# A change to a kernel

A Trainium2 kernel in raw Bass. Each change is traced through the code before it is run; then its result is given, and at the end why.

## The inputs

From the reference program:

~~~python
D_MODEL = 1024
BATCH = 1
SEQ = 512
DEPTH = 1
POOL_WINDOWS = (2, 4, 8, 16)
N_POOL_GROUPS = len(POOL_WINDOWS)
POOL_WIDTH = D_MODEL
POOL_GROUP = POOL_WIDTH // N_POOL_GROUPS
HEAD_DIM = 64
N_Q_HEADS = D_MODEL // HEAD_DIM
N_KV_HEADS = 2
GQA_GROUP = N_Q_HEADS // N_KV_HEADS
WINDOW = 128
BLOCK = 128
ROPE_DIM = HEAD_DIM // 4
ROPE_THETA = 500000.0
Q_WIDTH = N_Q_HEADS * HEAD_DIM
KV_WIDTH = N_KV_HEADS * HEAD_DIM
D_FF = 2816
CONV_WIDTH = 3
EPS = 1e-6
IN_WIDTH = POOL_WIDTH + Q_WIDTH + 2 * KV_WIDTH + 2 * D_MODEL
N_META = 16
GRID_W = 64
DN_HEADS = 4
DN_HEAD_DIM = 128
DN_WIDTH = DN_HEADS * DN_HEAD_DIM
DN_CHUNK = 64
CONV_W = 5
AT_Q_HEADS = 8
AT_KV_HEADS = 2
AT_HEAD_DIM = 64
AT_WIDTH = AT_Q_HEADS * AT_HEAD_DIM
AT_KV_WIDTH = AT_KV_HEADS * AT_HEAD_DIM
Q_BLOCK = 128
ROPE_THETA_2 = 10000.0
ROPE_AXIS_DIM = AT_HEAD_DIM // 2
D_FF_2 = 4 * D_MODEL
MIX_WIDTH = DN_WIDTH + AT_WIDTH
IN_COLS = 4 * DN_WIDTH + 4 * DN_HEADS + AT_WIDTH + 2 * AT_KV_WIDTH
def setup_inputs(seed=0):
    out = dict(first_inputs(seed))
    for name, value in second_inputs(seed + 1).items():
        if name != "x":
            out[name + "_2"] = value
    return out
def setup_inputs(seed=0):
    import zlib
    import numpy as np
    out = dict(_drawn_inputs(seed))
    spreads = {}
    factors = {'q_norm': 8.0,
     'k_norm': 8.0,
     'sinks': 53.69,
     'conv_b': 3.098,
     'dn_out_norm_2': 11.736,
     'q_norm_2': 24.29,
     'k_norm_2': 24.654,
     'norm_mix_pre_2': 2.869,
     'norm_mix_post_2': 4.116,
     'norm_mlp_pre_2': 15.132,
     'norm_mlp_post_2': 57.929}
    for name, (base, spread) in spreads.items():
        noise = np.random.default_rng([zlib.crc32(name.encode()), seed]).standard_normal(out[name].shape)
        drawn = base * np.exp(spread * noise) if base else spread * noise
        out[name] = __import__('jax').numpy.asarray(drawn.astype(out[name].dtype))
    for name, factor in factors.items():
        out[name] = (out[name] * factor).astype(out[name].dtype)
    return out
~~~

## The kernel

This version passes the check below. Parts that the changes do not touch are left out, as marked.

~~~python
from contextlib import ExitStack
import concourse.bass as bass
import numpy as np
from concourse import mybir
P = 128
F32 = mybir.dt.float32
F32R = mybir.dt.float32r
I32 = mybir.dt.int32
ALU = mybir.AluOpType
ACT = mybir.ActivationFunctionType
AX = mybir.AxisListType.X
T = 512
META = 16
L = META + T
HALF = L // 2
D = 1024
KT = D // P
# ... lines 18 to 23 left out
U_POOLIN = 0
U_KV = U_POOLIN + 8
U_Q = U_KV + 2
U_PM = U_Q + 8
U_GATE = U_PM + 2
# ... lines 29 to 43 left out
NV = 0
# ... lines 45 to 56 left out
def constants():
# ... lines 58 to 81 left out
    ang = np.zeros((P, L), np.float32)
# ... lines 83 to 86 left out
def wait(eng, sem, value):
    if isinstance(value, int) and value <= 0:
        return
    eng.wait_ge(sem, value)
# ... lines 91 to 96 left out
    def settle(self):
        self.eng.wait_ge(self.sem, self.base + self.n)
def build(nc, w_stream, w_ba, x_t, vec, cst, cst1, cst2, pos, out):
    ctx = ExitStack()
    with ctx:
# ... lines 102 to 105 left out
        ps = ctx.enter_context(nc.psum_tensor("ps", [P, 8, 512], F32))
        raw = [sb(f"raw{i}", [P, 8, P]) for i in range(2)]
        w_hi = [sb(f"w_hi{i}", [P, 8, P], F32R) for i in range(4)]
        w_lo = [sb(f"w_lo{i}", [P, 8, P], F32R) for i in range(4)]
        xT = sb("xT", [P, KT, L])
# ... lines 111 to 114 left out
        h_hi5, h_lo5 = (h[:].rearrange("p a b -> p (a b)")[:, 0:KT * T].rearrange("p (a b) -> p a b", b=T) for h in (h_hi, h_lo))
# ... lines 116 to 121 left out
        V = sb("V", [P, NV])
        ones = sb("ones", [P, P])
        AC = 23700
# ... lines 125 to 127 left out
        def vcol(name, i=0):
            return V[:, VOFF[name] + i:VOFF[name] + i + 1]
        class Area:
            def __init__(self, at=0):
                self.at = at
            def __call__(self, *shape):
                n = int(np.prod(shape))
# ... lines 135 to 139 left out
                if len(shape) == 3:
                    a = a.rearrange("p (a b c) -> p a b c", b=shape[1], c=shape[2])
                return a
# ... lines 143 to 148 stand in the diff
        mid = ar.at
        rope_c, rope_s = ar(T), ar(T)
        W0, W1 = ar(2, L), ar(2, L)
# ... lines 152 to 154 left out
        ang, nrd, ab = t1, t2, rinv
        posi = rs[:, 0, :].bitcast(I32)
        posf = rs[:, 1, :]
# ... lines 158 to 162 left out
        band = sb("band", [P, 256 + 64 + 1])
        cnt16 = band[:, 256:320]
        invf = band[:, 320:321]
# ... lines 166 to 168 left out
        n_rs = arena[:, AC - 5 * L:AC - 4 * L]
        n_ri = arena[:, AC - 6 * L:AC - 5 * L]
# ... lines 171 to 174 left out
        DQ, DK, DV = ar(4, L), ar(4, L), ar(4, L)
# ... lines 176 to 225 left out
        split_done = [sem(f"split_done{i}") for i in range(4)]
        unit_done = [sem(f"unit_done{i}") for i in range(4)]
        names = (
            "x_loaded0 x_loaded1 v_loaded c_loaded misc_loaded c2_loaded ba_loaded out_done "
# ... lines 230 to 236 stand in the diff
            "f_done x_pool t2_read k2_side k2_sqrt k2_dve kb2_done kb2_ready v2_turned v2_ready "
            "s2_ready mx2_ready e2_ready p2_ready pT2_ready pT2_copied o2_done o2_read att_hi att_ready "
            "pads_ready c_act dn_dve dn_c dn_sq dn_ss dn_sqrt dn_ready "
# ... lines 240 to 245 left out
        S = {n: sem(n) for n in names}
        ks_done, r_done, vn_done, vn_ready, s_done, st_ready, o_done, od_ready, kdt_ready = (
            [sem(f"{n}{d}") for d in range(2)] for n in
            ("ks_done", "r_done", "vn_done", "vn_ready", "s_done", "st_ready", "o_done", "od_ready", "kdt_ready"))
        def rounds(u, i=0):
            return u // 4 + i + 1
# ... lines 252 to 258 stand in the diff
            for i in range(min(first, n)):
                body(i)
            if n > first:
# ... lines 262 to 269 left out
        def q32(b):
            return slice(32 * b, 32 * b + 32)
        def half(d, second):
# ... lines 273 to 278 stand in the diff
        LEV_DVE = {"diag": 4, "N": 5, "AL": 6, "BE": 7, "Y": 15, "Y5": 16, "Y6": 20}
        def lev_pe(name, g):
            return LEV_PE[name] + g * (2 if name in ("Y5", "X5") else 1)
# ... lines 282 to 288 left out
        REAL = slice(META, L)
# ... lines 290 to 292 left out
        def _(sp):
            sp.dma_start(xT[:, 0:4, :], x_t[:, 0:4, :]).then_inc(S["x_loaded0"], 16)
            def load(i):
                for j in range(4):
                    if j >= 2:
                        sp.wait_ge(split_done[j - 2], i + 1)
                    elif not isinstance(i, int) or i > 0:
                        sp.wait_ge(split_done[j + 2], i)
                    sp.dma_start(raw[j % 2][:].rearrange("p a b -> p (a b)"),
                                 w_stream[ds(4 * i + j), :, :].rearrange("a p n -> p (a n)")
                                 ).then_inc(raw_ready[j % 2], 16)
# ... lines 304 to 310 stand in the diff
                    sp.dma_start(band[:], cst1).then_inc(S["misc_loaded"], 16)
                    sp.dma_start(posi, pos).then_inc(S["misc_loaded"], 16)
            N_FIRST = -(-U_AT2 // 4)
            rep(sp, N_FIRST, load)
            sp.wait_ge(S["h_ready"], 32)
            sp.dma_start(arena[:, p4 + 2 * L + 640:p4 + 4 * L + 640], cst2).then_inc(S["c2_loaded"], 16)
            sp.dma_start(wba32, w_ba).then_inc(S["ba_loaded"], 16)
            with sp.Fori(N_FIRST, N_UNITS // 4, 1) as i:
                load(i)
            for f in range(KT):
                if f % 2:
                    sp.wait_ge(S["x_ready"], 24 + f // 2 + 1)
                else:
                    sp.wait_ge(S["x_pool"], f // 2 + 1)
                sp.dma_start(out[:, f, :], xT[:, f, REAL]).then_inc(S["out_done"], 16)
            sp.wait_ge(S["out_done"], 16 * KT)
        @block.gpsimd
        def _(pool):
            def split(i):
                for j in range(4):
                    pool.wait_ge(raw_ready[j % 2], 16 * (2 * i + j // 2 + 1))
                    if not isinstance(i, int) or i > 0:
                        pool.wait_ge(unit_done[j], i)
                    pool.nop(nofuse=True)
                    pool.wait_ge(S["ones_ready"], 1)
                    pool.tensor_scalar(w_hi[j][:], raw[j % 2][:], 1.0, 1.0, ALU.mult, ALU.mult).then_inc(S["pool_step"], 1)
                    pool.wait_ge(S["pool_step"], 4 * i + j + 1)
                    pool.tensor_tensor(w_lo[j][:], raw[j % 2][:], w_hi[j][:], ALU.subtract).then_inc(split_done[j], 1)
# ... lines 339 to 370 left out
            for n, c, src in ((0, 0, BE), (1, 32, BE), (2, 0, AL), (3, 32, AL)):
                pool.wait_ge(S["x11_pool"], n + 1)
                m0 = 0 if n < 2 else 16
                pool.tensor_copy(X11[q32(n), :, c:c + 32], src[q32(n), m0:m0 + 16, :]).then_inc(S["x11_pool"], 1)
# ... lines 375 to 383 left out
            for st in range(NB):
                for d in range(2):
                    blk = blk_at(st, d)
                    wait(pool, s_done[d], 2 * st)
# ... lines 388 to 395 left out
            for f in range(0, KT, 2):
                pool.wait_ge(S["f2_ready"], f + 2)
                pool.tensor_tensor(xT[:, f, REAL], xT[:, f, REAL], arena[:, f * T:(f + 1) * T], ALU.add).then_inc(S["x_pool"], 1)
        @block.scalar
        def _(act):
            step = Steps(act, S["act_step"])
            def a(o, i, f, **kw):
                return nc.scalar.activation(o, i, f, **kw)
            def square(n, f, src, cols):
                wait(act, S["sq_used"], 8 * n + f - 1)
                a(n_sq[:, f % 2, 0:cols], src, ACT.Square).then_inc(S["sq_ready"], 1)
            def inverse_root(src, tmp, dst, scale, bias, done):
                step(a(tmp, src, ACT.Ln, scale=scale, bias=bias))
                step.settle()
                a(dst, tmp, ACT.Exp, scale=-0.5).then_inc(done, 1)
# ... lines 411 to 418 stand in the diff
            def first(x):
                return x[:, 0:T]
            def high(n, cols):
                dst = h_hi if cols.start == 0 else h_hi5
# ... lines 423 to 443 stand in the diff
                    act.wait_ge(S["rope_ready"], 4)
                a(sqb[:, t % 2, :], ps[:, n % 2, :], ACT.Square)
                a(qgb[:, t % 2, :], ps[:, n % 2, :], ACT.Copy, scale=gain).then_inc(S["tile_read"], 1)
            def qk_root(t):
                act.wait_ge(S["qk_side"], t + 1)
# ... lines 449 to 460 stand in the diff
                    a(vtok.rearrange("p a b -> p (a b)"), ps[:, 7, :], ACT.Copy).then_inc(S["v_ready"], 1)
                if t > 1:
                    qk_root(t - 1)
            qk_root(8)
# ... lines 465 to 473 stand in the diff
                    act.wait_ge(S["win_ready"], 4)
                if i < 8:
                    a(GA[:, i, :], ps[:, i % 2, :], ACT.Tanh, scale=0.5, bias=vcol("b_gate", 8 + i)).then_inc(S["tile_read"], 1)
                else:
                    wait(act, S["gp_done"], i - 9)
                    a(tg[:, i % 2, :], ps[:, i % 2, :], ACT.Tanh, scale=0.5, bias=vcol("b_gate", i - 8)).then_inc(S["tile_read"], 1)
# ... lines 480 to 486 stand in the diff
                b = 16 * (n % 2)
                for m in range(4):
                    a(s[:, m, :], s[:, m, :], ACT.Exp, bias=small[:, b + m:b + m + 1], accum_out=small[:, b + 8 + m:b + 9 + m])
                a(small[:, b + 12:b + 16], small[:, b + 4:b + 8], ACT.Exp).then_inc(S["exp_ready"], 1)
            def turned(n):
                act.wait_ge(S["pT_ready"], n + 1)
                wait(act, S["pv_done"], n)
                if n >= 4:
# ... lines 495 to 500 stand in the diff
                if n < 14:
                    exps(n + 2)
                    gate(n + 2)
            high(1, REAL)
            log_set()
            for f in range(KT - 1):
                act.wait_ge(S["x_ready"], f + 1)
                square(1, f, xT[:, f, REAL], T)
            product(act, U_OUT + 7)
            for f in range(KT):
                if f == 2:
                    act.wait_ge(S["x_ready"], KT)
                    square(1, KT - 1, xT[:, KT - 1, REAL], T)
                a(h_hi5[:, f, :], xT[:, f, REAL], ACT.Copy, scale=vcol("ffn_norm", f)).then_inc(S["hi_ready"], 1)
            root(1, ps[:, 7, :], first)
            def up(i):
                for h in range(2):
                    j = 2 * i + h
                    for e, dst in ((0, cg), (1, cv)):
                        q = 2 * h + e
                        act.wait_ge(S["up_scaled"], 4 * i + q + 1)
                        if isinstance(i, int):
                            wait(act, S["m1_ready"], j - 1)
                        else:
                            act.wait_ge(S["m1_ready"], 2 * i + (h - 1))
                        a(dst[:, h, :], ps[:, q, :], ACT.Identity, scale=V[:, ds(j + VOFF["conv_w"] + 2 * 2 * FT + e * FT)],
                          bias=V[:, ds(j + VOFF["conv_b"] + e * FT)]).then_inc(S["up_act"], 1)
# ... lines 528 to 530 left out
            def m_high(src, ready, tiles):
                def body(i):
                    act.wait_ge(S[ready], 4 if isinstance(i, int) and i == 0 else tiles)
                    for j in range(4):
                        k = 4 * i + j
                        if not isinstance(i, int) or i > 0:
                            act.wait_ge(unit_done[(us + j) % 4], ring_before(us, j, i))
                        a(g_hi[:, j, :], src[:, ds(k), :].rearrange("p a b -> p (a b)"), ACT.Copy).then_inc(S["ms_hi"], 1)
# ... lines 539 to 547 left out
            for j in range(2):
                act.wait_ge(unit_done[(us + j) % 4], ring_before(us, j, 5))
# ... lines 550 to 562 left out
            def k2_in(t, n, u, gain):
                product(act, u)
                wait(act, S["k2_side"], t - 1)
                if t == 1:
                    act.wait_ge(S["ba_split"], 3)
                wait(act, S["k2_dve"], t - 1)
                a(flat(sq2[t % 2]), two(n), ACT.Square)
                a(flat(val2[t % 2]), two(n), ACT.Copy, scale=gain).then_inc(S["t2_read"], 1)
# ... lines 571 to 751 left out
            def up2(i):
                for q in range(4):
                    act.wait_ge(S["relu_ready"], 4 * i + q + 1)
                    a(M2[:, ds(4 * i + q), :].rearrange("p a b -> p (a b)"), rb[:, q, :], ACT.Square).then_inc(S["m2_ready"], 1)
# ... lines 756 to 766 left out
        def _(pe):
            mm = nc.tensor.matmul
            def unit(u, i, work):
                pe.wait_ge(split_done[u % 4], rounds(u, i))
                last = work(w_hi[u % 4], w_lo[u % 4])
                last.then_inc(unit_done[u % 4], 1)
            def tile(u, i, dst, pieces=None):
                a_hi, a_lo = (h_hi, h_lo) if pieces else (h_hi5, h_lo5)
                def work(hi, lo):
                    for k in range(KT):
                        for n, (w, h) in enumerate(((hi, a_hi), (hi, a_lo), (lo, a_hi))):
                            for p, cols in enumerate(pieces or (slice(0, T),)):
                                last = mm(dst[p], w[:, k, :], h[:, k, cols], start=(k == 0 and n == 0),
                                          stop=(k == KT - 1 and n == 2))
                    return last
                unit(u, i, work)
            def tile_pair(u, n, dst, pieces=None, order=range(KT), ready=None):
                a_hi, a_lo = (h_hi, h_lo) if pieces else (h_hi5, h_lo5)
                for e in range(2):
                    pe.wait_ge(split_done[(u + e) % 4], rounds(u + e))
                for c, k in enumerate(order):
                    if ready:
                        pe.wait_ge(*ready(k))
                    else:
                        pe.wait_ge(S["h_ready"], parts_before(n) + k + 1)
                    for e in range(2):
                        hi, lo = w_hi[(u + e) % 4], w_lo[(u + e) % 4]
                        for m, (w, h) in enumerate(((hi, a_hi), (hi, a_lo), (lo, a_hi))):
                            for p, cols in enumerate(pieces or (slice(0, T),)):
                                last = mm(dst[e][p], w[:, k, :], h[:, k, cols], start=(c == 0 and m == 0),
                                          stop=(c == KT - 1 and m == 2))
                        if c == KT - 1:
                            last.then_inc(unit_done[(u + e) % 4], 1)
            def tile_group(u, n, count):
                for e in range(count):
                    pe.wait_ge(split_done[(u + e) % 4], rounds(u + e))
                for k in range(KT):
                    pe.wait_ge(S["h_ready"], parts_before(n) + k + 1)
                    for e in range(count):
                        hi, lo = w_hi[(u + e) % 4], w_lo[(u + e) % 4]
                        for m, (w, h) in enumerate(((hi, h_hi5), (hi, h_lo5), (lo, h_hi5))):
                            last = mm(ps[:, e, :], w[:, k, :], h[:, k, :], start=(k == 0 and m == 0), stop=(k == KT - 1 and m == 2))
                        if k == KT - 1:
                            last.then_inc(unit_done[(u + e) % 4], 1)
            def squares(n, f, dst, cols):
                pe.wait_ge(S["sq_ready"], 8 * n + f + 1)
                for p, c in enumerate(cols):
                    last = mm(dst[p], ones[:], n_sq[:, f % 2, c], start=(f == 0), stop=(f == KT - 1))
                last.then_inc(S["sq_used"], 1)
            def sum_all(n):
                pe.wait_ge(S["sq_used"], 8 * (n + 1))
# ... lines 818 to 843 stand in the diff
                    pe.wait_ge(S["tile_read"], 10)
# ... lines 845 to 852 stand in the diff
                pe.wait_ge(S["pg_ready"], 2 * k + 2)
                def work(hi, lo):
                    for g in range(2):
# ... lines 856 to 877 stand in the diff
                c = slice((blk - 1) * P, (blk + 1) * P) if blk else slice(0, P)
                for m in range(2):
                    o = 256 * m + (0 if blk else P)
                    for par in range(2):
                        K = KA if g == par else KB
                        r = slice(64 * par, 64 * par + 64)
                        last = mm(ps[:, 2 + par, o:256 * m + 256], Q[r, 4 * g + 2 * half + m, blk * P:(blk + 1) * P], K[r, c],
                                  start=True, stop=True)
                last.then_inc(S["s_ready"], 1)
            def turn(n):
                blk = n // 4
                pe.wait_ge(S["p_ready"], n + 1)
                wait(pe, S["pT_copied"], n)
# ... lines 891 to 895 left out
            def values(n):
                blk, g, half = n // 4, n // 2 % 2, n % 2
                pe.wait_ge(S["pT_copied"], n + 1)
                wait(pe, S["o_read"], n // 2 - 1)
                kbs = range(0 if blk else 1, 2)
                for kb in kbs:
                    for par in range(2):
                        last = mm(ps[64 * par:64 * par + 64, 6 + n // 2 % 2, 256 * half:256 * half + 256],
# ... lines 904 to 911 stand in the diff
                    scores(n + 2)
                values(n)
                if n < 14:
                    gate(n + 2)
            pe.wait_ge(S["o_read"], 8)
            pe.wait_ge(S["tile_read"], 34)
            tile_pair(U_OUT, 1, [[ps[:, 0, :]], [ps[:, 1, :]]])
# ... lines 919 to 922 left out
            def up(i):
                for q in range(4):
                    if isinstance(i, int) and q < 2:
                        if q == 0:
                            tile_pair(U_UP, 2, [[ps[:, 0, :]], [ps[:, 1, :]]])
                            sum_all(1)
                        continue
                    if isinstance(i, int):
                        wait(pe, S["up_read"], 4 * i + q - 3)
# ... lines 932 to 953 left out
            def down_last(u0, j0, n, beside=None):
                for e in range(2):
                    pe.wait_ge(split_done[(u0 + e) % 4], rounds(u0 + e))
                pe.wait_ge(S["ms_ready"], n)
                for f in range(KT):
                    for e in range(2):
                        hi, lo = w_hi[(u0 + e) % 4], w_lo[(u0 + e) % 4]
# ... lines 961 to 963 left out
                        if f == KT - 1 and e == 0:
                            last.then_inc(unit_done[u0 % 4], 1)
# ... lines 966 to 969 left out
                pe.nop(nofuse=True).then_inc(unit_done[(u0 + 1) % 4], 1)
# ... lines 971 to 978 left out
            def wide(n, u):
                wait(pe, S["t2_read"], n - 1)
# ... lines 981 to 1258 left out
            for f in range(1, KT):
                if f > 1:
                    wait(pe, S["sq_ready"], 24 + f - 1)
# ... lines 1262 to 1286 left out
        def _(dve):
            v = nc.vector
            step = Steps(dve, S["dve_step"])
            def parts(n, cols, normal, count=KT):
                w = cols.stop - cols.start
                hi, lo = (h_hi, h_lo) if cols.start == 0 else (h_hi5, h_lo5)
                def low(f):
                    dve.wait_ge(S["hi_ready"], parts_before(n) + f + 1)
                    v.tensor_tensor(lo[:, f, :], n_h[:, f % 2, 0:w], hi[:, f, :], ALU.subtract).then_inc(S["h_ready"], 1)
                for f in range(count):
                    if f >= 2:
                        dve.wait_ge(S["h_ready"], parts_before(n) + f - 1)
                    normal(f, n_h[:, f % 2, 0:w])
                    if f:
                        low(f - 1)
                low(count - 1)
            def gained(name, cols):
                w = cols.stop - cols.start
                def normal(f, dst):
                    v.scalar_tensor_tensor(out=dst, in0=xT[:, f, cols], scalar=vcol(name, f), in1=n_ri[:, 0:w],
                                           op0=ALU.mult, op1=ALU.mult).then_inc(S["hn_ready"], 1)
# ... lines 1308 to 1342 stand in the diff
                wait(dve, S["win_ready"], g)
                src, d = u2, 1
                for n in range(g + 1):
                    dst = (W0, W1)[n % 2]
                    lo = 2 * d - 1
                    step(v.tensor_tensor(dst[:, :, lo:L], src[:, :, lo:L], src[:, :, lo - d:L - d], ALU.add))
                    step.settle()
                    src, d = dst, 2 * d
                other = W1 if src is W0 else W0
                cnt = cnt16[:, 16 * g:16 * g + 16].unsqueeze(1).to_broadcast([P, 2, 16])
                step(v.tensor_tensor(other[:, :, 0:16], src[:, :, META:META + 16], cnt, ALU.mult))
                step.settle()
                step(v.tensor_tensor(u2[:, :, META:META + 16], other[:, :, 0:16], u2[:, :, META:META + 16], ALU.subtract))
                v.scalar_tensor_tensor(out=u2[:, :, META + 16:L], in0=src[:, :, META + 16:L], scalar=1.0 / d,
                                       in1=u2[:, :, META + 16:L], op0=ALU.mult, op1=ALU.subtract).then_inc(S["win_ready"], 1)
            def window_parts(g):
                dve.wait_ge(S["win_ready"], g + 1)
                if g >= 2:
                    product(dve, U_PM)
                s = slice(2 * (g % 2), 2 * (g % 2) + 2)
                x = U[:, 2 * g:2 * g + 2, REAL]
                step(v.tensor_copy(g_hi[:, s, :], x))
                step.settle()
                v.tensor_tensor(g_lo[:, s, :], x, g_hi[:, s, :], ALU.subtract).then_inc(S["pg_ready"], 1)
            def qk(t):
                out_ = KA if t == 0 else Q[:, t - 1, :]
                dve.wait_ge(S["tile_read"], (9 if t == 0 else t + 10))
                if t == 0:
                    dve.wait_ge(S["rope_ready"], 4)
                wait(dve, S["qk_dve"], t)
                step(v.stream_shuffle(t2, qgb[:, t % 2, :], ROT1))
                step(v.tensor_tensor(t1, qgb[:, t % 2, :], rope_c, ALU.mult))
                step.settle()
                step(v.tensor_tensor(t2, t2, rope_s, ALU.mult))
                step.settle()
                step(v.tensor_tensor(t1, t1, t2, ALU.add))
                step.settle()
                dve.wait_ge(S["qk_sqrt"], t + 1)
# ... lines 1381 to 1394 stand in the diff
                s = sm[n % 2][:, :, lo:256]
                dve.wait_ge(S["s_ready"], n + 1)
                wait(dve, S["pT_ready"], n - 1)
                m = band[:, lo:256].unsqueeze(1).to_broadcast([P, 4, 256 - lo])
                v.tensor_tensor(s, ps[:, 2:4, :].rearrange("p a (b c) -> p (a b) c", c=256)[:, :, lo:256], m, ALU.add
# ... lines 1400 to 1404 left out
                hs = V[:, s0:s0 + 8].rearrange("p (a b) -> p a b", b=4)[:, :, 2 * (n % 2):2 * (n % 2) + 2]
# ... lines 1406 to 1411 left out
                v.tensor_tensor(four(4), four(0), hs, ALU.add).then_inc(S["mx_ready"], 1)
            def normalise(n):
                b = 16 * (n % 2)
                lo = 0 if n >= 4 else P
                s = sm[n % 2][:, :, lo:256]
                dve.wait_ge(S["exp_ready"], n + 1)
                den = small[:, b + 8:b + 12]
                step(v.tensor_tensor(den, den, small[:, b + 12:b + 16], ALU.add))
# ... lines 1420 to 1422 left out
                v.tensor_tensor(s, s, den.unsqueeze(2).to_broadcast([P, 4, 256 - lo]), ALU.mult).then_inc(S["p_ready"], 1)
            def gate_pool(i):
                dve.wait_ge(S["tile_read"], 26 + i + 1)
                dve.wait_ge(S["pm_read"], 8)
                v.scalar_tensor_tensor(out=U[:, i, REAL], in0=tg[:, i % 2, :], scalar=1.0, in1=U[:, i, REAL],
                                       op0=ALU.add, op1=ALU.mult).then_inc(S["gp_done"], 1)
            def attn_out(n):
                blk, g = n // 4, n // 2 % 2
                dve.wait_ge(S["pv_done"], n + 1)
                dve.wait_ge(S["tile_read"], 18 + 4 * g + 4)
                ga = GA[:, 4 * g:4 * g + 4, blk * P:(blk + 1) * P]
                v.scalar_tensor_tensor(out=ga, in0=ga, scalar=1.0, in1=ps[:, 6 + n // 2 % 2, :].rearrange("p (a b) -> p a b", b=P),
                                       op0=ALU.add, op1=ALU.mult).then_inc(S["o_read"], 1)
            masked_max(0)
# ... lines 1437 to 1442 stand in the diff
                    normalise(n + 1)
                if n == 5:
                    attn_out(3)
                if n % 2 and n != 3:
                    attn_out(n)
                if 7 <= n < 15:
                    gate_pool(n - 7)
            def mixed(f, dst):
                if f == 0:
                    dve.wait_ge(S["gp_done"], 8)
                    dve.wait_ge(S["o_read"], 8)
                    dve.wait_ge(S["tile_read"], 34)
                v.scalar_tensor_tensor(out=dst, in0=GA[:, f, :], scalar=0.5, in1=U[:, f, REAL], op0=ALU.mult, op1=ALU.add
                                       ).then_inc(S["hn_ready"], 1)
            parts(1, REAL, mixed)
            def add_squares(n, f):
                if f == 0:
                    return
                dve.wait_ge(S["sq_ready"], 8 * n + f + 1)
                if f > 1:
# ... lines 1463 to 1472 stand in the diff
                if f:
                    add_squares(1, f - 1)
            for f in range(KT):
                low_of("ffn_norm", 2, f)
# ... lines 1477 to 1479 left out
            def up(i):
                for h in range(2):
                    j = 2 * i + h
                    for e, dst in ((0, cg), (1, cv)):
                        q = 2 * h + e
                        w = VOFF["conv_w"] + e * FT
                        if h == 0 and e == 0:
                            product(dve, U_UP, i)
                            v.tensor_tensor(ps[:, 0, :], ps[:, 0, :], n_ri[:, 0:T], ALU.mult).then_inc(S["up_scaled"], 1)
                        if q < 3:
                            product(dve, U_UP + q + 1, i)
                            v.tensor_tensor(ps[:, q + 1, :], ps[:, q + 1, :], n_ri[:, 0:T], ALU.mult).then_inc(S["up_scaled"], 1)
                        dve.wait_ge(S["up_act"], 4 * i + q + 1)
                        v.scalar_tensor_tensor(out=dst[:, h, 1:T], in0=ps[:, q, 0:T - 1], scalar=V[:, ds(j + (w + 2 * FT))],
                                               in1=dst[:, h, 1:T], op0=ALU.mult, op1=ALU.add).then_inc(S["dve_up"], 1)
                        dve.wait_ge(S["dve_up"], 4 * i + q + 1)
                        v.scalar_tensor_tensor(out=dst[:, h, 2:T], in0=ps[:, q, 0:T - 2], scalar=V[:, ds(j + w)],
                                               in1=dst[:, h, 2:T], op0=ALU.mult, op1=ALU.add).then_inc(S["up_read"], 1)
# ... lines 1498 to 1502 left out
            def m_low(src, n0, j, i):
                dve.wait_ge(S["ms_hi"], n0 + 4 * i + j + 1)
                v.tensor_tensor(g_lo[:, j, :], src[:, ds(4 * i + j), :].rearrange("p a b -> p (a b)"), g_hi[:, j, :],
                                ALU.subtract).then_inc(S["ms_ready"], 1)
# ... lines 1507 to 1517 left out
            for f in range(KT):
                dve.wait_ge(S["f_done"], f + 1)
                v.tensor_tensor(xT[:, f, REAL], xT[:, f, REAL], ps[:, f, :], ALU.add).then_inc(S["x_ready"], 1)
# ... lines 1521 to 1529 left out
            v.tensor_tensor(wba_lo[:, :, 0:16], wba32, wba_hi[:, :, 0:16], ALU.subtract).then_inc(S["ba_split"], 1)
# ... lines 1531 to 1533 left out
            for t in range(5):
                dve.wait_ge(S["t2_read"], 1 if t == 0 else t + 2)
                wait(dve, S["k2_dve"], t)
# ... lines 1537 to 1621 left out
            def conv_norm(d):
                dst = (DQ if d < 4 else DK)[:, d % 4, :]
# ... lines 1624 to 1656 left out
            for n in range(NB):
                for d in range(2):
                    sp = 3 - blk_at(n, d)
# ... lines 1660 to 1672 left out
            kk = ps[0:META, 0, 0:64].rearrange("p (a b) -> p a b", b=META)
# ... lines 1674 to 1844 left out
def kernel(**inputs):
    import concourse.bacc as _bacc
    from concourse.bass_utils import run_bass_kernel_spmd as _run
    I = {k: np.asarray(v) for k, v in inputs.items()}
# ... lines 1849 to 1865 left out
    vec = np.ascontiguousarray(np.concatenate([
# ... lines 1867 to 1881 left out
~~~

## The check

Each version is built for the chip and then run in the instruction-level simulator with its race detector on. The run must end, and the outputs must be finite and agree with the reference within bounds. A version can fail by a data race, a semaphore race, a deadlock, NaN or inf, wrong values, a read of memory that it has not written, or a refusal by the build. The simulator fills memory that was never written with NaN and refuses most reads of bytes that still belong to an earlier tile. The race detector takes semaphore waits and drains, with what follows from them, as order. Queue order serves between TensorE's matmuls and transposes, except in the row-tile case below; on another engine it does not order a compute instruction's write after an earlier compute instruction's read, whatever the distance. It also counts as data races, when nothing orders them, two engines on one PSUM bank and 32-partition quadrant, reads included; two matmuls from different row tiles of one tiling mode into one bank and quadrant; and two Pool instructions in which different Q7 cores both read or both write the same 16 partitions, the cores being counted from each operand's start partition. A wait on an engine's compute instruction covers its earlier compute instructions. Most reads of SBUF or PSUM bytes last written under another tensor's name are refused, padding included.

## Change 1, to the kernel above

~~~diff
--- before.py
+++ after.py
@@ -143,6 +143,7 @@
         ar = Area()
         U = ar(8, L)
         Q = ar(8, T)
+        SQ = Q
         KA, KB = ar(T), ar(T)
         vtok = ar(NB, P)
         small = ar(64)
@@ -230,7 +231,7 @@
             "pool_step act_step dve_step "
             "sq_ready sq_used sum_done rs_ready "
             "hn_ready hi_ready h_ready x_ready ones_ready "
-            "tile_read rope_ready qk_side qk_sqrt qk_dve kb_done kb_ready v_turned v_ready "
+            "in_scaled tile_read rope_ready qk_side qk_sqrt qk_dve kb_done kb_ready v_turned v_ready "
             "win_ready pg_ready pm_read gp_done "
             "s_ready s_read mx_ready exp_ready p_ready pT_ready pT_copied pv_done o_read "
             "up_scaled up_act dve_up up_read silu_ready m1_ready relu_ready m2_ready ms_hi ms_ready f2_ready "
@@ -252,7 +253,7 @@
         def parts_before(n):
             return 8 * n - (4 if n > 4 else 0)
         def normed_before(n):
-            return parts_before(n) - (8 if n > 2 else 0)
+            return parts_before(n) - (16 if n > 2 else 8)
         def product(eng, u, i=0):
             eng.wait_ge(unit_done[u % 4], rounds(u, i))
         def rep(eng, n, body, first=1):
@@ -273,6 +274,7 @@
             return slice(64, 128) if bool(d) != bool(second) else slice(0, 64)
         def pair(d, p):
             return (2 * p + 1, 2 * p) if d else (2 * p, 2 * p + 1)
+        SUMMED = (0, 1, 3, 4)
         LEVELS = [(0, 8), (1, 0)]
         LEV_PE = {"P5": 1, "Y5": 3, "X5": 4, "P6": 7, "Y6": 9}
         LEV_ACT = {"P5": 1, "Y5": 3, "X5": 5, "P6": 11, "Y6": 13}
@@ -304,7 +306,6 @@
                     if isinstance(i, int) and i == 0:
                         if j == 0:
                             sp.dma_start(xT[:, 4:8, :], x_t[:, 4:8, :]).then_inc(S["x_loaded1"], 16)
-                            sp.dma_start(V[:], vec).then_inc(S["v_loaded"], 16)
                         if j == 1:
                             sp.dma_start(C[:], cst).then_inc(S["c_loaded"], 16)
                 if isinstance(i, int) and i == 0:
@@ -411,8 +412,8 @@
             def log_set():
                 act.preload_act_table_set("natural_log_exp_and_others")
             def root(n, src, w):
-                if n in (1, 3, 4):
-                    act.wait_ge(S["sum_done"], (n + 2) // 2)
+                if n in SUMMED:
+                    act.wait_ge(S["sum_done"], SUMMED.index(n) + 1)
                 else:
                     act.wait_ge(S["sq_used"], 8 * (n + 1))
                 inverse_root(src, w(n_rs), w(n_ri), 1.0 / D, vcol("eps"), S["rs_ready"])
@@ -423,21 +424,21 @@
                 for f in range(KT):
                     act.wait_ge(S["hn_ready"], normed_before(n) + f + 1)
                     a(dst[:, f, :], n_h[:, f % 2, 0:cols.stop - cols.start], ACT.Copy).then_inc(S["hi_ready"], 1)
+            act.dma_start(V[:], vec).then_inc(S["v_loaded"], 16)
             log_set()
-            for f in range(KT):
-                act.wait_ge(S["x_loaded0" if f < 4 else "x_loaded1"], 16)
-                square(0, f, xT[:, f, REAL], T)
-            act.wait_ge(S["v_loaded"], 16)
+            for p in range(2):
+                act.wait_ge(S[f"x_loaded{p}"], 16)
+                act.wait_ge(S["v_loaded"], 16)
+                for f in range(4 * p, 4 * p + 4):
+                    a(h_hi5[:, f, :], xT[:, f, REAL], ACT.Copy, scale=vcol("attn_norm", f)).then_inc(S["hi_ready"], 1)
+                for f in range(4 * p, 4 * p + 4):
+                    a(SQ[:, f, :], xT[:, f, REAL], ACT.Square).then_inc(S["sq_ready"], 1)
             root(0, ps[:, 7, :], first)
-            high(0, REAL)
             act.wait_ge(S["rope_ready"], 2)
             a(rope_s, nrd, ACT.Sin).then_inc(S["rope_ready"], 1)
             a(rope_c, ab, ACT.Sin, scale=-1.0, bias=vcol("half_pi")).then_inc(S["rope_ready"], 1)
-            for f in range(8):
-                product(act, U_POOLIN + f)
-                a(U[:, f, REAL], ps[:, f % 2, :], ACT.Copy).then_inc(S["tile_read"], 1)
             def qk_in(t, n, u, gain):
-                product(act, u)
+                act.wait_ge(S["in_scaled"], t + 1 if t == 0 else t + 2)
                 wait(act, S["qk_side"], t - 1)
                 wait(act, S["qk_dve"], t - 1)
                 if t == 0:
@@ -449,12 +450,13 @@
                 inverse_root(ps[:, 2 + t % 2, :], rs[:, t % 2, :], rs[:, t % 2, :], 1.0 / 64, vcol("eps"), S["qk_sqrt"])
             log_set()
             qk_in(0, 8, U_KV, vcol("k_norm"))
-            product(act, U_KV + 1)
+            act.wait_ge(S["in_scaled"], 2)
             a(vT, ps[:, 1, :], ACT.Copy).then_inc(S["tile_read"], 1)
-            qk_root(0)
             for t in range(1, 9):
                 qk_in(t, 9 + t, U_Q + t - 1, vcol("q_norm"))
                 if t == 1:
+                    qk_root(0)
+                if t == 3:
                     act.wait_ge(S["kb_done"], 1)
                     a(KB, ps[:, 6, :], ACT.Copy).then_inc(S["kb_ready"], 1)
                     act.wait_ge(S["v_turned"], 1)
@@ -465,9 +467,9 @@
             def pooled_out(k):
                 product(act, U_PM + k)
                 for j in range(4):
-                    a(U[:, 4 * k + j, REAL], ps[:, 2 + j, :], ACT.Copy, scale=vcol("pool_scale", 4 * k + j)).then_inc(S["pm_read"], 1)
+                    a(U[:, 4 * k + j, REAL], ps[:, 4 + j, :], ACT.Copy, scale=vcol("pool_scale", 4 * k + j)).then_inc(S["pm_read"], 1)
             def gate(i):
-                product(act, U_GATE + i)
+                act.wait_ge(S["in_scaled"], 10 + i + 1)
                 if i == 0:
                     act.wait_ge(S["qk_dve"], 9)
                     act.wait_ge(S["v_turned"], 1)
@@ -480,7 +482,6 @@
             gate(0)
             pooled_out(0)
             gate(1)
-            pooled_out(1)
             def exps(n):
                 s = sm[n % 2] if n >= 4 else sm[n % 2][:, :, P:2 * P]
                 act.wait_ge(S["mx_ready"], n + 1)
@@ -495,6 +496,7 @@
                     a(pT[:, 0, :], ps[:, 4, :], ACT.Copy)
                 a(pT[:, 1, :], ps[:, 5, :], ACT.Copy).then_inc(S["pT_copied"], 1)
             exps(0)
+            pooled_out(1)
             exps(1)
             for n in range(16):
                 turned(n)
@@ -818,26 +820,36 @@
                 mm(ps[:, 7, :], ones[:], n_rs[:, 0:T], start=True, stop=True).then_inc(S["sum_done"], 1)
             ALL = [slice(0, T)]
             pe.wait_ge(S["ones_ready"], 1)
-            for f in range(KT):
-                squares(0, f, [ps[:, 7, :]], ALL)
-            tile_pair(U_POOLIN, 0, [[ps[:, 0, :]], [ps[:, 1, :]]])
+            def first_tile(dst):
+                hi, lo = w_hi[U_POOLIN % 4], w_lo[U_POOLIN % 4]
+                pe.wait_ge(S["pool_step"], 1)
+                for k in range(KT):
+                    pe.wait_ge(S["h_ready"], k + 1)
+                    mm(dst, hi[:, k, :], h_hi5[:, k, :], start=(k == 0), stop=False)
+                    mm(dst, hi[:, k, :], h_lo5[:, k, :], start=False, stop=False)
+                pe.wait_ge(split_done[U_POOLIN % 4], 1)
+                for k in range(KT):
+                    last = mm(dst, lo[:, k, :], h_hi5[:, k, :], start=False, stop=(k == KT - 1))
+                last.then_inc(unit_done[U_POOLIN % 4], 1)
+            first_tile(ps[:, 0, :])
+            tile(U_POOLIN + 1, 0, [ps[:, 1, :]])
+            sum_all(0)
             for f in range(2, 8):
-                wait(pe, S["tile_read"], f - 1)
-                tile(U_POOLIN + f, 0, [ps[:, f % 2, :]])
+                wait(pe, S["tile_read"], f - 3)
+                tile(U_POOLIN + f, 0, [ps[:, f % 4, :]])
             def qk_side(t):
                 pe.wait_ge(S["tile_read"], (9 if t == 0 else t + 10))
                 wait(pe, S["qk_sqrt"], t - 1)
                 mm(ps[:, 2 + t % 2, :], cst_ap("blk64"), sqb[:, t % 2, :], start=True, stop=True).then_inc(S["qk_side"], 1)
-            pe.wait_ge(S["tile_read"], 7)
+            pe.wait_ge(S["tile_read"], 5)
             tile(U_KV, 0, [ps[:, 0, :]])
-            pe.wait_ge(S["tile_read"], 8)
+            pe.wait_ge(S["tile_read"], 6)
             tile(U_KV + 1, 0, [ps[:, 1, :]])
             pe.wait_ge(S["c_loaded"], 16)
-            qk_side(0)
             for t in range(1, 9):
                 pe.wait_ge(S["tile_read"], t + 8)
                 tile(U_Q + t - 1, 0, [ps[:, (9 + t) % 2, :]])
-                if t == 1:
+                if t == 3:
                     pe.wait_ge(S["qk_dve"], 1)
                     mm(ps[:, 6, :], cst_ap("swap"), KA, start=True, stop=True).then_inc(S["kb_done"], 1)
                     pe.wait_ge(S["rs_ready"], 1)
@@ -845,8 +857,7 @@
                     for b in range(NB):
                         last = nc.tensor.transpose(ps[:, 7, b * P:(b + 1) * P], vT[:, b * P:(b + 1) * P], cst_ap("ident"))
                     last.then_inc(S["v_turned"], 1)
-                if t > 1:
-                    qk_side(t - 1)
+                qk_side(t - 1)
             qk_side(8)
             def pooled(k):
                 pe.wait_ge(S["win_ready"], 2 * k + 2)
@@ -856,22 +867,13 @@
                         for f in range(2):
                             for kk in range(2):
                                 for n, (w, h) in enumerate(((hi, g_hi), (hi, g_lo), (lo, g_hi))):
-                                    last = mm(ps[:, 2 + 2 * g + f, :], w[:, 4 * g + 2 * f + kk, :], h[:, 2 * g + kk, :],
+                                    last = mm(ps[:, 4 + 2 * g + f, :], w[:, 4 * g + 2 * f + kk, :], h[:, 2 * g + kk, :],
                                               start=(kk == 0 and n == 0), stop=(kk == 1 and n == 2))
                     return last
                 unit(U_PM + k, 0, work)
             def gate(i):
                 pe.wait_ge(S["tile_read"], 18 + i - 1)
                 tile(U_GATE + i, 0, [ps[:, i % 2, :]])
-            gate(0)
-            pe.wait_ge(S["qk_dve"], 9)
-            pooled(0)
-            gate(1)
-            pe.wait_ge(S["pm_read"], 4)
-            pooled(1)
-            pe.wait_ge(S["pm_read"], 8)
-            pe.wait_ge(S["kb_ready"], 1)
-            pe.wait_ge(S["v_ready"], 1)
             def scores(n):
                 blk, g, half = n // 4, n // 2 % 2, n % 2
                 wait(pe, S["s_read"], n)
@@ -904,8 +906,17 @@
                                   vtok[:, blk - 1 + kb, 64 * g:64 * g + 64], pT[:, kb, 256 * par:256 * par + 256],
                                   start=(kb == kbs[0]), stop=(kb == 1))
                 last.then_inc(S["pv_done"], 1)
+            gate(0)
+            pe.wait_ge(S["kb_ready"], 1)
+            pe.wait_ge(S["v_ready"], 1)
+            pooled(0)
+            gate(1)
+            pe.wait_ge(S["qk_dve"], 9)
             scores(0)
+            pe.wait_ge(S["pm_read"], 4)
+            pooled(1)
             scores(1)
+            pe.wait_ge(S["pm_read"], 8)
             for n in range(16):
                 turn(n)
                 if n < 14:
@@ -1308,35 +1319,54 @@
                 return normal
             v.memset(ones[:], 1.0).then_inc(S["ones_ready"], 1)
             v.memset(U[:, :, 0:META], 0.0)
-            dve.wait_ge(S["v_loaded"], 16)
+            def low_of(name, n, f):
+                dve.wait_ge(S["hi_ready"], parts_before(n) + f + 1)
+                v.scalar_tensor_tensor(out=h_lo5[:, f, :], in0=xT[:, f, REAL], scalar=vcol(name, f), in1=h_hi5[:, f, :],
+                                       op0=ALU.mult, op1=ALU.subtract).then_inc(S["h_ready"], 1)
+            for p in range(2):
+                for f in range(4 * p, 4 * p + 4):
+                    low_of("attn_norm", 0, f)
+                for f in range(4 * p, 4 * p + 4):
+                    if f:
+                        dve.wait_ge(S["sq_ready"], f + 1)
+                        if f > 1:
+                            dve.wait_ge(S["sq_used"], f)
+                        v.tensor_tensor(n_rs[:, 0:T], n_rs[:, 0:T] if f > 1 else SQ[:, 0, :], SQ[:, f, :], ALU.add
+                                        ).then_inc(S["sq_used"], 2 if f == 1 else 1)
             for name, n, c in (("q_norm", 1, 0.125), ("q_norm2", 1, 0.125), ("b_gate", 16, 0.5), ("pool_scale", 8, 0.5),
                                ("dn_norm", 1, 0.5)):
                 x = V[:, VOFF[name]:VOFF[name] + n]
                 step(v.tensor_scalar(x, x, c, None, ALU.mult))
             dve.wait_ge(S["rs_ready"], 1)
-            parts(0, REAL, gained("attn_norm", REAL))
-            dve.wait_ge(S["misc_loaded"], 32)
-            step(v.tensor_copy(posf, posi))
-            step.settle()
-            step(v.tensor_scalar(ang, posf, invf, None, ALU.mult))
-            step.settle()
-            big = 12582912.0
-            step(v.tensor_scalar(ab, ang, 1.0 / (2 * np.pi), None, ALU.mult))
-            step.settle()
-            step(v.tensor_scalar(ab, ab, big, None, ALU.add))
-            step.settle()
-            step(v.tensor_scalar(ab, ab, big, None, ALU.subtract))
-            step.settle()
-            src = ang
-            for c, dst in ((6.28125, nrd), (0.0019340515136718750, ang), (1.2556659146e-06, nrd)):
-                step(v.scalar_tensor_tensor(out=dst, in0=ab, scalar=-c, in1=src, op0=ALU.mult, op1=ALU.add))
-                step.settle()
-                src = dst
-            v.tensor_scalar(nrd, nrd, 3.1415925, -3.1415925, ALU.min, ALU.max).then_inc(S["rope_ready"], 1)
-            dve.wait_ge(S["rope_ready"], 1)
-            step(v.tensor_scalar(ang, nrd, -1.0, None, ALU.mult))
-            step.settle()
-            v.tensor_tensor(ab, nrd, ang, ALU.max).then_inc(S["rope_ready"], 1)
+            def pool_in(f):
+                product(dve, U_POOLIN + f)
+                v.tensor_tensor(U[:, f, REAL], ps[:, f % 4, :], n_ri[:, 0:T], ALU.mult).then_inc(S["tile_read"], 1)
+            def scaled_in(u, bank):
+                product(dve, u)
+                v.tensor_tensor(ps[:, bank, :], ps[:, bank, :], n_ri[:, 0:T], ALU.mult).then_inc(S["in_scaled"], 1)
+            def rope_angles():
+                dve.wait_ge(S["misc_loaded"], 32)
+                step(v.tensor_copy(posf, posi))
+                step.settle()
+                step(v.tensor_scalar(ang, posf, invf, None, ALU.mult))
+                step.settle()
+                big = 12582912.0
+                step(v.tensor_scalar(ab, ang, 1.0 / (2 * np.pi), None, ALU.mult))
+                step.settle()
+                step(v.tensor_scalar(ab, ab, big, None, ALU.add))
+                step.settle()
+                step(v.tensor_scalar(ab, ab, big, None, ALU.subtract))
+                step.settle()
+                src = ang
+                for c, dst in ((6.28125, nrd), (0.0019340515136718750, ang), (1.2556659146e-06, nrd)):
+                    step(v.scalar_tensor_tensor(out=dst, in0=ab, scalar=-c, in1=src, op0=ALU.mult, op1=ALU.add))
+                    step.settle()
+                    src = dst
+                v.tensor_scalar(nrd, nrd, 3.1415925, -3.1415925, ALU.min, ALU.max).then_inc(S["rope_ready"], 1)
+                dve.wait_ge(S["rope_ready"], 1)
+                step(v.tensor_scalar(ang, nrd, -1.0, None, ALU.mult))
+                step.settle()
+                v.tensor_tensor(ab, nrd, ang, ALU.max).then_inc(S["rope_ready"], 1)
             def windows(g):
                 u2 = U[:, 2 * g:2 * g + 2, :]
                 dve.wait_ge(S["tile_read"], 2 * g + 2)
@@ -1381,14 +1411,27 @@
                 v.tensor_tensor(out_, t1, rs[:, t % 2, :], ALU.mult).then_inc(S["qk_dve"], 1)
             step(v.reciprocal(cnt16, cnt16))
             step.settle()
-            for g in range(4):
+            for g in range(3):
+                pool_in(2 * g)
+                pool_in(2 * g + 1)
                 windows(g)
                 if g < 2:
                     window_parts(g)
-            for t in range(9):
-                qk(t)
+                if g == 1:
+                    rope_angles()
+            pool_in(6)
+            pool_in(7)
+            scaled_in(U_KV, 0)
+            windows(3)
+            scaled_in(U_KV + 1, 1)
+            for t in range(1, 9):
+                scaled_in(U_Q + t - 1, (9 + t) % 2)
+                qk(t - 1)
+            scaled_in(U_GATE, 0)
+            qk(8)
             window_parts(2)
             window_parts(3)
+            scaled_in(U_GATE + 1, 1)
             def masked_max(n):
                 b = 16 * (n % 2)
                 lo = 0 if n >= 4 else P
@@ -1437,6 +1480,8 @@
             masked_max(1)
             normalise(0)
             for n in range(16):
+                if 1 <= n < 15:
+                    scaled_in(U_GATE + n + 1, (n + 1) % 2)
                 if n < 14:
                     masked_max(n + 2)
                 if n < 15:
@@ -1463,10 +1508,6 @@
                     dve.wait_ge(S["sq_used"], 8 * n + f)
                 v.tensor_tensor(n_rs[:, 0:T], n_rs[:, 0:T] if f > 1 else n_sq[:, 0, 0:T], n_sq[:, f % 2, 0:T], ALU.add
                                 ).then_inc(S["sq_used"], 2 if f == 1 else 1)
-            def low_of(name, n, f):
-                dve.wait_ge(S["hi_ready"], parts_before(n) + f + 1)
-                v.scalar_tensor_tensor(out=h_lo5[:, f, :], in0=xT[:, f, REAL], scalar=vcol(name, f), in1=h_hi5[:, f, :],
-                                       op0=ALU.mult, op1=ALU.subtract).then_inc(S["h_ready"], 1)
             for f in range(KT):
                 product(dve, U_OUT + f)
                 v.tensor_tensor(xT[:, f, REAL], xT[:, f, REAL], ps[:, f % 2, :], ALU.add).then_inc(S["x_ready"], 1)
~~~

### Trace

1. Hunks in order.
 - `SQ = Q`: alias over the arena region of `Q`.
 - New semaphore `in_scaled`.
 - `normed_before` subtracts 16 or 8.
 - `SUMMED` list.
 - SP loses the `V` load; ACT gains it.
 - `root` indexes `sum_done` by `SUMMED`.
 - ACT opening: `h_hi5` copies scaled by `attn_norm`, squares into `SQ`, pool-in evacuation removed, `qk_in` waits on `in_scaled`, `qk_root(0)` and the KB/V evacuation moved later.
 - `pooled_out` uses banks 4-7; `gate` waits on `in_scaled`; `pooled_out(1)` follows `exps(0)`.
 - PE: `first_tile`, `sum_all(0)`, pool-in banks `f % 4`, shifted `tile_read` waits, `swap` at t == 3, `pooled` in banks 4-7, prologue reordered.
 - DVE: `low_of`, square sum, `pool_in`, `scaled_in`, rope arithmetic wrapped in `rope_angles()`, new order of windows, qk and gates.

2. The `V` load. ACT issues it and waits `v_loaded` at 16 before the first `vcol("attn_norm", f)`. DVE loses its own wait, but `low_of` waits `hi_ready` 1, whose increment follows ACT's wait. The V column scalings come after that, so they are ordered too.

3. Square sum. ACT writes `SQ[:, 0..3]`, then 4..7, one `sq_ready` each. DVE f = 1 waits `sq_ready` 2, adds SQ0 and SQ1 and increments `sq_used` by 2; f = 2 waits 2 and makes 3; f = 4 waits `sq_ready` 5 and `sq_used` 4; f = 7 waits 7 and makes 8. `sum_all(0)` waits 8 and fills bank 7. The total per norm stays 8, so `8 * n` elsewhere holds. `root(0)` waits `sum_done` 1, `root(1)` 2, norms 3 and 4 wait 3 and 4. `SQ` becomes `Q` only after `rs_ready` 1, which follows that chain.

4. Does the `hn_ready` arithmetic hold? Norm 0 no longer increments it. `normed_before(1)` = 8 - 8 = 0; `normed_before(3)` = 24 - 16 = 8, after norm 1's eight. `hi_ready` and `h_ready` still gain eight from norm 0. Consistent.

5. `first_tile`. `pool_step` 1 comes from the Pool `tensor_scalar` that writes `w_hi[0]`, so the hi passes have their weights. The lo pass waits `split_done[0]` 1. The accumulation group in bank 0 starts once, at k = 0, and ends at k = 7 of the lo pass. The per-token factor `n_ri` is equal on all partitions, from the ones matmul, so scaling after the product is algebraically right.

6. Pool-in banks. f = 2, 3 go to banks 2, 3 without a needed read; f = 4 waits `tile_read` 1, f = 7 waits 4. KV at bank 0 waits 5 (f = 4 read), bank 1 waits 6 (f = 5 read). `qk_side(0)` in bank 2 waits 9, past the reads of f = 6 and 7. DVE does the first 8 `tile_read` increments; ACT's ninth waits `in_scaled` 1, which follows them, so the two sources are ordered.

7. Can the qk section deadlock? DVE: `scaled_in(U_KV, 0)`, windows(3), `scaled_in(U_KV + 1, 1)`, then at t = 1 `scaled_in(U_Q, 0)` and qk(0). qk(0) needs `qk_sqrt` 1, from ACT after `qk_in(1)`, which needs `in_scaled` 3, already given. `qk_root(0)` needs `qk_side` 1, which PE issues after the Q0 tile. At t = 3, PE needs `qk_dve` 1, given at DVE's t = 1. Middle trip t = 5: `in_scaled` 7 is the fifth Q tile's, matching t + 2. At the end gate(0) uses `in_scaled` 11 = 10 + 0 + 1 and DVE gives it before qk(8). No cycle appears.

8. Banks 4-7 for pooled. PE waits `kb_ready` and `v_ready` before pooled(0), closing banks 6 and 7. pooled(1) waits `pm_read` 4, and turn(0) comes after `pm_read` 8. Scores in banks 2 and 3 wait `qk_dve` 9.

9. Removed lines and the waits that went with them. Before the change DVE executed, in the straight line, `dve.wait_ge(S["misc_loaded"], 32)` ahead of the rope arithmetic, and only later `step(v.reciprocal(cnt16, cnt16))`. `cnt16` is `band[:, 256:320]`, written by SP's `sp.dma_start(band[:], cst1).then_inc(S["misc_loaded"], 16)`. Now the wait is inside `rope_angles()`, called under `if g == 1`, after windows(1). The reciprocal still stands before `for g in range(3)`. Does anything earlier on DVE order the band load?

10. The DVE waits before the reciprocal are `hi_ready` 1..8, `sq_ready` up to 8, `sq_used` up to 7, and `rs_ready` 1. Their ancestors are the x loads, `v_loaded`, Pool splits of j = 0 and 1 with `raw_ready`, `ones_ready`, the PE tiles 0 and 1 and `sum_done`. None of these is `misc_loaded`. SP does issue the band load after `split_done[1]` reaches 1, but issue is not landing: the Trainium skill's DMA page says only the full completion increment shows the data has landed. So the DMA write of `band` and DVE's in-place read and write of `cnt16` are unordered. windows(0) also reads `cnt16` before any such wait.

11. What shows first? In time, PE must run tile 1's 24 matmuls of 512 columns after `split_done[1]`, then the ones matmul, Ln and Exp, while the band load of about 164 KB sits behind one or two weight loads. The data has probably landed, so a read of unwritten memory is less likely than a report of the missing order. The detector reports the pair whatever the timing. `posi` is safe: it is read after the wait inside `rope_angles()`.

12. Weighing. Counts, banks and waits of the new scheme close as traced; left-out lines could hold other uses of `sum_done` or `n_ri`, which are not judged. The one certain fault is the reciprocal of `cnt16` ahead of `misc_loaded`, present on every schedule. A read of unwritten bytes is only a timing possibility. The forecast is a data race between the SP load of `band` and DVE's reciprocal.

Verdict before the run: it fails with a data race (chance of passing: 4 in 100).

### Result

The version failed with a data race.

~~~text
RaceCondition: Single-core race (core 0)
READ(band) without proper synchronization with prior op WRITE(band) that updates misc_loaded to 16, but this READ only waited on misc_loaded >= 0. The prior op is SDMA packets on HWDGE queue of SP (qSPDynamicHW) engines 0,1,2,3,4,5,6,7,8,9,10,11,12,13,14,15 (#7 on engine 0).
Prior Instruction I-61 :  SP DMACopy out=[dt.float32@band_set:[[321, 128], [1, 321]]] in=[dt.float32@in_cst1_set:[[321, 128], [1, 321]]] queue=qSPDynamicHW mode=Copy oob_is_err=True cce_op=AluOpType.bypass single_packet=False ant_dge_precooked=True  update:S[misc_loaded]+=16
Current Instruction I-7103 : DVE Reciprocal wait:S[rs_ready]>=1 out=[dt.float32@band_set+256:[[321, 128], [1, 64]]] in=[dt.float32@band_set+256:[[321, 128], [1, 64]]]  update:S[dve_step]++1
~~~

## Trying a fix

Steps 9 and 10 found it: I-7103, the DVE reciprocal of `cnt16`, lacks the `misc_loaded` wait on I-61's `band` load. Separately, step 7 stops short of `attn_out(1)`: it needs `tile_read` 22, hence `in_scaled` 14, which DVE gives only at n = 2. `attn_out(3)` repeats this.

~~~diff
--- before.py
+++ after.py
@@ -1410,4 +1410,5 @@
                 dve.wait_ge(S["qk_sqrt"], t + 1)
                 v.tensor_tensor(out_, t1, rs[:, t % 2, :], ALU.mult).then_inc(S["qk_dve"], 1)
+            dve.wait_ge(S["misc_loaded"], 32)
             step(v.reciprocal(cnt16, cnt16))
             step.settle()
@@ -1487,7 +1488,10 @@
                 if n < 15:
                     normalise(n + 1)
-                if n == 5:
+                if n == 2:
+                    attn_out(1)
+                if n == 6:
                     attn_out(3)
-                if n % 2 and n != 3:
+                    attn_out(5)
+                if n % 2 and n > 5:
                     attn_out(n)
                 if 7 <= n < 15:
~~~

The wait at 32 covers both SP loads before `cnt16` is touched; SP issues them without needing later DVE work. The deferred `attn_out` calls follow the scaling of gates 3 and 7, keep `o_read` in order, and still precede what `values(4)` and `values(6)` need. The main risk is `n_ri`, now live through the gates, overlapping an arena tile in left-out lines. A pass is more likely than not. Chance of passing: 72 in 100.

The patched version passed the check.

The run confirms that the two hunks together pass. The patched version was not run on a chip. It cures the missing order and keeps the change; the wait left in `rope_angles()` is now redundant but harmless. No run showed the hang or tested the `attn_out` hunk alone. That hunk puts `attn_out(1)`, `attn_out(3)` and `attn_out(5)` one trip later, the last only to keep `o_read` in order.

## Why change 1 failed

Only the full completion count of a DMA shows that its data has landed; the rule is on the Trainium skill's DMA page. Before change 1, the straight-line wait at 32 protected the reciprocal and, through it, `windows(0)`. A chip has the same missing order and can invert stale bytes, or have its result overwritten by the late DMA. How often is not run.

The second fault, found by reading and shown by no run, rests on another rule: an engine may not wait for a result that needs an increment it makes itself later. Before the change, ACT's `gate(3)` and `gate(7)` waited for PE's product alone, so DVE could wait inside `attn_out` for a gate read. Now DVE's own `scaled_in` stands between the two.

The trace in hindsight. The forecast was right about the race, and steps 9 and 10 decided it. Step 12 is false in "Counts, banks and waits of the new scheme close as traced" and "The one certain fault". At DVE's n = 1, `in_scaled` stands at 13 and ACT's `gate(3)` needs 14; at n = 5 it stands at 17 and `gate(7)` needs 18. DVE would hang in `attn_out` both times. No run shows this hang. The patched version lacks it: `attn_out(1)` moves to n = 2 and `attn_out(3)` to n = 6, each after the needed `scaled_in`. Step 7 traced only the qk section. Step 11's landing time was a guess.

To carry over. When a wait moves into a helper called later, list every access to the buffers its semaphore covers and check that each is still ordered after the load, by this wait or by another. When an engine takes over a producing step, check that its own earlier waits do not depend on a later trip of that step.
